# A change to a kernel

A Trainium2 kernel in raw Bass. Each change is traced through the code before it is run; then its result is given, and at the end why.

## The inputs

From the reference program:

~~~python
D_MODEL = 1024
BATCH = 1
SEQ = 512
DEPTH = 1
DEC_BATCH = 1
DEC_SEQ = 64
PAST_LEN = 512
CHUNK = 64
N_META = 16
QBLOCK = 128
EPS = 1e-6
D_SSM = 2 * D_MODEL
SSM_HEAD_DIM = 64
SSM_HEADS = D_SSM // SSM_HEAD_DIM
SSM_GROUPS = 8
SSM_HPG = SSM_HEADS // SSM_GROUPS
D_STATE = 128
CONV_W = 4
D_CONV = D_SSM + 2 * SSM_GROUPS * D_STATE
ATTN_HEADS = 16
ATTN_HEAD_DIM = 64
D_ATTN = ATTN_HEADS * ATTN_HEAD_DIM
D_FF = 2816
OFF_XBC = D_SSM
OFF_DT = OFF_XBC + D_CONV
OFF_Q = OFF_DT + SSM_HEADS
OFF_K = OFF_Q + D_ATTN
OFF_V = OFF_K + D_ATTN
OFF_F = OFF_V + D_ATTN
OFF_GS = OFF_F + ATTN_HEADS
OFF_GA = OFF_GS + D_MODEL
D_IN_PROJ = OFF_GA + D_MODEL
kernel_name = 'fox_ssd_gated_hybrid_stream'
~~~

The reference program's inputs, by name, type and shape:

~~~text
x_prompt: float32 [1, 512, 1024]
x_sample: float32 [1, 64, 1024]
cache_k: float32 [1, 1, 512, 16, 64]
cache_v: float32 [1, 1, 512, 16, 64]
cache_logf: float32 [1, 1, 512, 16]
state_ssm: float32 [1, 1, 32, 64, 128]
state_conv: float32 [1, 1, 3, 4096]
meta_tokens: float32 [16, 1024]
norm_ffn1: float32 [1, 1024]
ffn1_w_in: float32 [1, 1024, 5632]
ffn1_w_out: float32 [1, 2816, 1024]
norm_mix: float32 [1, 1024]
w_in: float32 [1, 1024, 11312]
conv_w: float32 [1, 4, 4096]
conv_b: float32 [1, 4096]
dt_bias: float32 [1, 32]
a_log: float32 [1, 32]
d_skip: float32 [1, 32]
f_bias: float32 [1, 16]
ssm_norm: float32 [1, 2048]
w_br_ssm: float32 [1, 2048, 1024]
w_br_attn: float32 [1, 1024, 1024]
w_out: float32 [1, 1024, 1024]
norm_ffn2: float32 [1, 1024]
ffn2_w_in: float32 [1, 1024, 5632]
ffn2_w_out: float32 [1, 2816, 1024]
norm_final: float32 [1024]
~~~

## The kernel

This version passes the check below. Parts that the changes do not touch are left out, as marked.

~~~python
from contextlib import ExitStack, contextmanager
import concourse.bass as bass
from concourse import mybir
F32 = mybir.dt.float32
F32R = mybir.dt.float32r
BF16 = mybir.dt.bfloat16
ALU = mybir.AluOpType
ACT = mybir.ActivationFunctionType
AX = mybir.AxisListType
P = 128
D = 1024
SAMPLE = 64
META = 16
SEQ = 512
PROMPT = META + SEQ
TOK = SAMPLE + PROMPT
PAST = 512
KT = D // P
FF = 2816
# ... lines 20 to 38 left out
TILES = 5
ROWS = [128, 128, 128, 128, TOK - 512]
HALF = TOK // 2
BANK = 512
PC_CONVW, PC_CONVB, PC_NORM, PC_SSMN, PC_STATE, PC_END = 0, 128, 160, 192, 208, 304
# ... lines 44 to 46 left out
CW = CP_ + PROMPT
CO = CW - 3
# ... lines 49 to 51 left out
DENSE = TOK - META
# ... lines 53 to 59 left out
    def up(self, k=1):
        self.n += k
        return self()
# ... lines 63 to 130 left out
    before = {6: [("rows", 1, 0)] * (g == 0)}
# ... lines 132 to 148 left out
    for at, piece in enumerate(pieces(duos)):
# ... lines 150 to 163 left out
    at = [step[1:3] for step in order].index((0, 2))
    return [("rows", 0, 1)] + order[:at] + [("cache",)] + order[at:]
def gates_window():
    order, half = [], 0
    for at, piece in enumerate(pieces(range(DUOS, DUOS + GATE_DUOS))):
# ... lines 169 to 181 left out
            order.append(("cache",))
        if at == 6:
            order.append(("stage", 0))
# ... lines 185 to 196 stand in the diff
LAST_STEPS = SSD_STEPS + gates_window()
def shared(n, c):
    return MID[n] == "q1" and c % 2 == 0
# ... lines 200 to 210 left out
    before = PAST if t == 0 else t * P - SAMPLE
# ... lines 212 to 214 left out
def fox_ssd_hybrid_kernel(nc, x_prompt, x_sample, cache_k, cache_v, cache_logf, state_ssm, state_conv,
# ... lines 216 to 221 left out
    with ctx:
        def sb(name, shape, dt=F32, scope=ctx):
            return scope.enter_context(nc.sbuf_tensor(name, shape, dt))
        def sem(name):
            return ctx.enter_context(nc.semaphore(name))
# ... lines 227 to 238 left out
        ones = sb("ones", [P, P])
# ... lines 240 to 247 left out
        epsb = sb("epsb", [P, 1])
        rcol = sb("rcol", [P, 16])
        ps = ctx.enter_context(nc.psum_tensor("ps", [P, 8 * BANK], F32))
        passed, met = sem("passed"), sem("met")
        def bank(b, n, rows=P, at=0):
            return ps[0:rows, b * BANK + at:b * BANK + at + n]
# ... lines 254 to 263 left out
        def ffn_buffers(scope, tag, names, tok):
            return {n: sb(n + tag, FFN_BUFFERS[n][0] + [tok], FFN_BUFFERS[n][1], scope) for n in names}
        with ExitStack() as s:
            F1 = ffn_buffers(s, "1", ("h", "rs", "full", "xbh", "xbl", "act", "ss"), TOK)
            xin = sb("xin", [P, TILES, D], F32, s)
            prow = sb("prow", [P, 3, P], F32, s)
        with ExitStack() as s:
            sb("t_behind_h", [P, KT + 3, TOK], F32, s)
            tcol = sb("tcol", [48, 8], F32, s)
            tx = sb("tx", [48, TOK], F32, s)
            tb = sb("tb", [48, TOK], F32, s)
            tsteps = sb("tsteps", [48, TOK], F32, s)
            tsum = sb("tsum", [48, TOK], F32, s)
            tdec = sb("tdec", [32, TOK], F32, s)
            tstack = sb("tstack", [P, TOK], F32, s)
            tcm = sb("tcm", [16, SAMPLE + META], F32, s)
            tcs = sb("tcs", [16, PAST + SAMPLE + META], F32, s)
            nb0 = sb("nb0", [16, 2, PAST + P], F32, s)
# ... lines 282 to 305 stand in the diff
                xdd = sb("xdd", [P, 2, 256], F32, g)
                xsk = sb("xsk", [P, 2, 256], F32, g)
                eb = sb("eb", [P, 4, P], F32, g)
# ... lines 309 to 320 left out
            with ExitStack() as g:
                bias = sb("bias", [P, 2, PAST + P + PROMPT], F32, g)
# ... lines 323 to 327 left out
                ktok = sb("ktok", [P, TILES, 256], F32, g)
# ... lines 329 to 331 left out
                rinv = sb("rinv", [P, 4], F32, g)
        with ExitStack() as s:
            sb("x_behind_z", [P, 19516], F32, s)
# ... lines 335 to 343 stand in the diff
        par_in, consts, par_T, par_ready = sem("par_in"), sem("consts"), sem("par_T"), sem("par_ready")
        raw_ready = [sem("raw_ready0"), sem("raw_ready1")]
        hi_ready, split_done, key_split = sem("hi_ready"), sem("split_done"), sem("key_split")
        cleared = sem("cleared")
        lin_out, act_free, dve_free = sem("lin_out"), sem("act_free"), sem("dve_free")
        gated, full_ready, xhi_ready, x_ready = sem("gated"), sem("full_ready"), sem("xhi_ready"), sem("x_ready")
# ... lines 350 to 356 stand in the diff
        heads_left, ssd_left = sem("heads_left"), sem("ssd_left")
        z_used, hist_ready = sem("z_used"), sem("hist_ready")
        tap0_ready, taps_done, tanh_ready, cv_done = sem("tap0_ready"), sem("taps_done"), sem("tanh_ready"), sem("cv_done")
        brow_in, sraw_in, sraw_T, sini_ready = sem("brow_in"), sem("sraw_in"), sem("sraw_T"), sem("sini_ready")
        dec_ready, cst_T, cst_ready, cst_out = sem("dec_ready"), sem("cst_T"), sem("cst_ready"), sem("cst_out")
        xb_T, xb_ready, cb_ready, cbm_ready = sem("xb_T"), sem("xb_ready"), sem("cb_ready"), sem("cbm_ready")
        seg_ready, e_ready, m_ready, xd_ready = sem("seg_ready"), sem("e_ready"), sem("m_ready"), sem("xd_ready")
        st_ready, s_ready, yo_ready, yd_ready = sem("st_ready"), sem("s_ready"), sem("yo_ready"), sem("yd_ready")
        y_used, yg_ready, sq_done, rv_ready = sem("y_used"), sem("yg_ready"), sem("sq_done"), sem("rv_ready")
        rt_ready, yn_ready, yT_T, yT_ready, yT_out = (sem(n) for n in ("rt_ready", "yn_ready", "yT_T", "yT_ready", "yT_out"))
        st_sample = sem("st_sample")
        sf_T, sto_ready, sto_out = sem("sf_T"), sem("sto_ready"), sem("sto_out")
        kc_in, vc_in, kc_T, kc_ready = sem("kc_in"), sem("vc_in"), sem("kc_T"), sem("kc_ready")
        ktok_T, ktok_ready, k_out, v_out = sem("ktok_T"), sem("ktok_ready"), sem("k_out"), sem("v_out")
        bias_in = [sem("bias_in0"), sem("bias_in1")]
        qk_ready, s_free, p_ready, p_T = (sem(n) for n in ("qk_ready", "s_free", "p_ready", "p_T"))
        pt_ready, pv_ready, o_ready, pz_ready = sem("pt_ready"), sem("pv_ready"), sem("o_ready"), sem("pz_ready")
        o_T, oT_ready, oT_out = sem("o_T"), sem("oT_ready"), sem("oT_out")
        stage_in = [sem("stage_in0"), sem("stage_in1")]
        fin_T, fin_ready, y_out = sem("fin_T"), sem("fin_ready"), sem("y_out")
# ... lines 377 to 387 left out
        X_MIX = KT + FF // P + 2 * KT
# ... lines 389 to 391 left out
        def _(sp):
# ... lines 393 to 442 left out
            def load_bias(i, hh):
                b, hd = hh % 2, i * 4 + hh
                for q in range(2):
                    sp.dma_start(bias[64 * q:64 * q + 64, b, 0:PAST + P],
                                 bias0_rows[bass.ds(hd, 1), q, :].to_broadcast([64, PAST + P])).then_inc(bias_in[b], 16)
# ... lines 448 to 456 left out
            def mid(now, steps):
                for step in flat(steps):
# ... lines 459 to 506 left out
                    elif kind == "leave":
# ... lines 508 to 512 left out
                        sp.sem_inc(heads_left, 1)
# ... lines 514 to 519 left out
            sp.wait_ge(t_act, 4)
# ... lines 521 to 525 left out
            sp.sem_inc(heads_left, 1)
# ... lines 527 to 545 left out
        def _(pool):
            chain = Count()
            def link(ins):
                ins.then_inc(gch, 1)
                pool.wait_ge(gch, chain.up())
# ... lines 551 to 563 left out
            pool.memset(ones[:, :], 1.0).then_inc(consts, 1)
# ... lines 565 to 577 left out
            pool.dma_start(h_spill, F1["h"][:, :, :].rearrange("p k t -> p (k t)")).then_inc(h_out, 16)
            for dst, src in ((clf[:, :, :], cache_logf[0, 0].rearrange("(a p) h -> p a h", p=P)),
                             (tcol[0:32, 0:1], dt_bias.rearrange("o h -> h o")),
# ... lines 581 to 587 stand in the diff
            pool.memset(nb0[:, 1, 0:PAST + SAMPLE], -NEG)
            pool.memset(nb0[:, 0, PAST + SAMPLE + META:], -NEG).then_inc(t_pool, 1)
            nsplit, hparts = Count(SPLITS_MIX), Count()
# ... lines 591 to 605 left out
                    ins.then_inc(split_done, 1)
            def mid(now, steps):
                for step in flat(steps):
# ... lines 609 to 620 stand in the diff
                            pool.wait_ge(yg_ready, now * 10 + (PRIMED + 5))
                        m, b = ROWS[t], (g + t) % 2
                        pool.wait_ge(act_free, freed(i, step[1], t))
                        settle()
                        link(pool.tensor_scalar(zt[0:m, b, :], zt[0:m, b, :], 1.0, None, ALU.add))
# ... lines 626 to 633 stand in the diff
                        hist = par[:, PC_STATE:PC_STATE + 96].rearrange("p (r t) -> p t r", r=3)
                        pool.memset(xp[:, :, CS_ + SAMPLE:CP_], 0.0)
                        pool.tensor_copy(xp[:, 0:2, 0:3], hist[:, bass.ds(i * 4 + 2 * g, 2), :])
                        pool.tensor_copy(xp[:, 2:3, 0:3], hist[:, bass.ds(i * 2 + (16 + g), 1), :])
                        pool.tensor_copy(xp[:, 3:4, 0:3], hist[:, bass.ds(i * 2 + (24 + g), 1), :]).then_inc(hist_ready, 1)
                    elif kind == "s1":
# ... lines 640 to 645 left out
                        for dst, src in ((xd, tokt[0:m, t, bass.ds(hs + 32, 4)]), (xdd, tokt[0:m, t, bass.ds(hs + 64, 4)]),
                                         (xsk, dsk[0:m, bass.ds(hs, 4)])):
                            last = pool.tensor_tensor(dst[0:m, b, :].rearrange("p (h c) -> p h c", h=4), xv,
                                                      src.unsqueeze(2).to_broadcast([m, 4, HD]), ALU.mult)
                        last.then_inc(xd_ready, 1)
                    elif kind == "fetch":
                        pool.wait_ge(ssd_left, i + 1)
                        settle()
                        pool.memset(pp[:, :, 0:SAMPLE], 0.0).then_inc(pz_ready, 1)
# ... lines 655 to 661 stand in the diff
                                .then_inc(stage_in[g], 16)
                            to += c1 - c0
            mid(0, FIRST_STEPS)
            pool.wait_ge(h_out, 16)
            pool.wait_ge(x_ready, X_MIX)
            link(pool.memset(qz[:, :, :], 0.0))
# ... lines 668 to 671 left out
            for src, t0 in ((os_spill, 0), (os_spill, KT)):
                with looped(pool, 4, [], []) as i:
                    for b in range(2):
                        pool.wait_ge(x_ready, i * 2 + (n + b - 1))
# ... lines 676 to 683 left out
            for k in range(KT):
                pool.wait_ge(x_ready, n + k + 1)
                to = 0
                for c0, c1 in KEPT:
                    pool.dma_start(G2["h"][:, k, to:to + c1 - c0], h_spill[:, k * TOK + c0:k * TOK + c1]).then_inc(h_back[k // 2], 16)
                    to += c1 - c0
        @block.scalar
        def _(act):
            st = Stream()
            chain, full, roots, scaled = Count(), Count(), Count(), Count()
# ... lines 694 to 696 left out
            def link(ins):
                ins.then_inc(ach, 1)
                act.wait_ge(ach, chain.up())
# ... lines 700 to 713 left out
            def square(m):
                if m >= 3:
                    act.wait_ge(sq_used, roots.n * (KT - 1) + m - 2)
                dst = G["ss"][:, :] if m == 0 else G["full"][:, m % 2, :]
                act.activation(dst, G["h"][:, m, :], ACT.Square).then_inc(sq_ready, 1)
            def root(b):
                act.wait_ge(ss_summed, roots.up())
                act.activation(in_quarters(G["rs"][:, :]), spare(b, half), ACT.Sqrt, scale=1.0 / D, bias=epsb[:, 0:1])\
                    .then_inc(root_ready, 1)
# ... lines 723 to 725 left out
            def ffn(slots, hh, b, last=False):
                def gate_duo(i, n):
                    st.out.up(2)
                    act.wait_ge(a_ready, full(PRIMED + 1))
                    act.activation(G["act"][:, :], G["act"][:, :], ACT.Silu).then_inc(gated, 1)
                    act.wait_ge(full_ready, full(PRIMED + 1))
                    act.activation(hh[:, bass.ds(i * 2 + n, 1), 0:2 * half], G["full"][:, n:n + 1, :], ACT.Copy).then_inc(xhi_ready, 1)
# ... lines 733 to 775 left out
            G = F1
# ... lines 777 to 795 left out
            for f in range(KT):
                act.wait_ge(lin_out, f + 1)
                upper_g(xah, f, NORM_FFN1, bank(4 + 2 * (f % 2), TOK))
                act.activation(G["h"][:, f, :], bank(4 + 2 * (f % 2), TOK), ACT.Copy).then_inc(act_free, 1)
            act.wait_ge(act_free, KT)
# ... lines 801 to 815 stand in the diff
                    t = k % 5
                    m, nb = ROWS[t], key_blocks(t)
                    act.wait_ge(p_T, i * JOBS + (k + 1))
                    if k >= 2:
                        act.wait_ge(pv_ready, i * JOBS + (k - 1))
                    act.activation(pt[:, k % 2, :].rearrange("p (b q) -> p b q", b=TILES)[:, 0:nb, 0:m],
                                   bank(6, TILES * P).rearrange("p (b q) -> p b q", b=TILES)[:, 0:nb, 0:m],
# ... lines 823 to 831 left out
            def mid(now, steps):
                for step in flat(steps):
# ... lines 834 to 838 left out
                    elif kind == "lin":
# ... lines 840 to 843 left out
                        if k == "z":
                            zb = (g + t) % 2
                            act.wait_ge(z_used, i * 10 + (PRIMED + 5 * g + t - 1))
                            if steps is FIRST_STEPS:
                                act.wait_ge(rs_ready, roots())
                                act.activation(zt[0:m, zb, :], bank(b, 256, m), ACT.Tanh, scale=rcol[0:m, 8 + t:9 + t])
                                act.activation(zr[0:m, zb, :], bank(b, 256, m), ACT.Copy, scale=rcol[0:m, t:t + 1]).then_inc(act_free, 1)
                            else:
                                act.activation(zt[0:m, zb, :], bank(b, 256, m), ACT.Tanh, scale=0.5)
                                act.activation(zr[0:m, zb, :], bank(b, 256, m), ACT.Copy).then_inc(act_free, 1)
# ... lines 854 to 861 stand in the diff
                            act.activation(xp[:, j, CP_:CP_ + HALF - SAMPLE], bank(b, HALF - SAMPLE, at=SAMPLE), ACT.Copy)
                            act.activation(xp[:, j, CP_ + HALF - SAMPLE:CW], bank(b + 1, HALF), ACT.Copy).then_inc(act_free, 1)
                        elif k == "v":
                            act.activation(vt[0:m, t, :], bank(b, 256, m), ACT.Copy).then_inc(act_free, 1)
                        elif k in ("q0", "q1"):
                            p = int(k == "q1")
                            act.activation(in_halves(qz[0:HD, 2 * p, :]), halves(b)[0:HD], ACT.Copy, scale=-SCALE)
                            act.activation(in_halves(qz[HD:P, 2 * p + 1, :]), halves(b)[HD:P], ACT.Copy, scale=-SCALE).then_inc(act_free, 1)
                        elif k == "gate":
# ... lines 871 to 873 left out
                            act.activation(out[:, HALF - META:], bank(b + 1, HALF), ACT.Tanh, scale=0.5).then_inc(act_free, 1)
# ... lines 875 to 877 left out
                        if t == OUTS[k] - 1:
                            st.duo.up()
                    elif kind == "rsrow":
# ... lines 881 to 889 stand in the diff
                    elif kind == "t2a":
                        act.wait_ge(t_dve, 2)
                        act.activation(tdec[:, :], tdec[:, :], ACT.Exp)
                        act.activation(tstack[96:128, :], tsum[0:32, :], ACT.Exp).then_inc(t_act, 1)
                    elif kind == "t4":
                        act.wait_ge(t_pe, 2)
                        tk = bank(6, TILES * P).rearrange("p (t c) -> p t c", t=TILES)
# ... lines 897 to 900 left out
                        act.activation(lft[0:80, 4, 0:48], lt[0:80, 4, 0:48], ACT.Copy).then_inc(t_act, 1)
                    elif kind == "prep":
# ... lines 903 to 905 left out
                        act.activation(sini[:, :], bank(6, 256), ACT.Copy).then_inc(sini_ready, 1)
# ... lines 907 to 909 left out
                        act.activation(dec[:, :, 4], brow[:, :, TOK - 1], ACT.Exp).then_inc(dec_ready, 1)
                    elif kind == "tap0":
# ... lines 912 to 916 left out
                        act.activation(cvt[:, j % 2, :], xp[:, j, 0:CO], ACT.Identity, scale=parh[:, bass.ds(col, 1)],
                                       bias=parh[:, bass.ds(col + PC_CONVB, 1)]).then_inc(tap0_ready, 1)
                    elif kind == "tanh":
# ... lines 920 to 922 left out
                        act.activation(th[:, :], cvt[:, j % 2, :], ACT.Tanh).then_inc(tanh_ready, 1)
                    elif kind == "cst":
                        act.wait_ge(cst_T, i * 2 + (PRIMED + g + 1))
                        if g == 0:
                            act.wait_ge(heads_left, i + 1)
# ... lines 928 to 930 left out
                    elif kind == "s1":
# ... lines 932 to 937 left out
                        act.activation(eb[0:m, :, 0:m], eb[0:m, :, 0:m], ACT.Exp).then_inc(e_ready, 1)
# ... lines 939 to 944 left out
                    elif kind == "s3a":
                        act.wait_ge(rv_ready, i * 2 + (g + 1))
                        act.activation(ssq[:, 0:4], ssq[:, 0:4], ACT.Sqrt)
                        act.activation(ssq[0:80, 4:5], ssq[0:80, 4:5], ACT.Sqrt).then_inc(rt_ready, 1)
                    elif kind == "s3":
                        for j, b in enumerate((6, 4)):
# ... lines 951 to 953 left out
                            act.activation(yT[:, j, :], bank(b, TOK), ACT.Copy,
                                           scale=par[:, bass.ds(i * 4 + (PC_SSMN + 2 * g + j), 1)]).then_inc(yT_ready, 1)
# ... lines 956 to 960 left out
                    elif kind == "enter":
                        act.wait_ge(ssd_left, i + 1)
                        for n in range(3):
                            act.wait_ge(ktok_T, i * 3 + (n + 1))
                            m, t1 = ROWS[2 * n], min(2 * n + 2, TILES)
                            act.activation(ktok[0:m, 2 * n:t1, :].rearrange("p t c -> p (t c)"), bank(4 + n, 256 * (t1 - 2 * n), m),
                                           ACT.Copy).then_inc(ktok_ready, 1)
                    elif kind == "cache":
                        for p in range(2):
                            act.wait_ge(kc_T, i * 2 + (p + 1))
                            act.activation(kcT[:, p, :], bank(7 - 3 * p, PAST), ACT.Copy).then_inc(kc_ready, 1)
                    elif kind == "leave":
                        for p in range(2):
                            act.wait_ge(o_T, i * 2 + (p + 1))
                            act.activation(oT[:, p, :], bank(4 + 2 * p, TOK), ACT.Copy).then_inc(oT_ready, 1)
                    elif kind == "oa":
# ... lines 977 to 979 left out
                        act.activation(G2["xbh"][:, g, :], G2["h"][:, g, :], ACT.Copy).then_inc(xhi_ready, 1)
# ... lines 981 to 1021 left out
            for f in range(KT):
# ... lines 1023 to 1025 left out
                act.activation(G["full"][:, f % 2, :], G["h"][:, f, :], ACT.Copy,
                               scale=par[:, PC_NORM + KT * NORM_FINAL + f:PC_NORM + KT * NORM_FINAL + f + 1]).then_inc(sc_ready, 1)
        @block.vector
        def _(dve):
            st = Stream()
            chain, full, xhi, nsplit = Count(), Count(), Count(), Count()
# ... lines 1032 to 1034 left out
            def link(ins):
                ins.then_inc(dch, 1)
                dve.wait_ge(dch, chain.up())
# ... lines 1038 to 1056 left out
                ins = dve.tensor_tensor(G["ss"][:, :], G["ss"][:, :], G["full"][:, m % 2, :], ALU.add)
# ... lines 1058 to 1073 left out
            def ffn(slots, hh, hl, last=False):
                def gate_duo(i, n):
                    rs = in_halves(G["rs"][:, :])
                    dve.wait_ge(lin_out, st.out.up())
                    dve.tensor_tensor(in_halves(G["act"][:, :]), halves(4 * n, half=half), rs, ALU.mult).then_inc(a_ready, 1)
                    dve.wait_ge(lin_out, st.out.up())
                    link(dve.tensor_tensor(in_halves(G["full"][:, n, :]), halves(4 * n + 2, half=half), rs, ALU.mult))
                    dve.wait_ge(gated, hid.up())
                    dve.tensor_tensor(G["full"][:, n, :], G["full"][:, n, :], G["act"][:, :], ALU.mult).then_inc(full_ready, 1)
                    full.up()
                    dve.wait_ge(full_ready, full(PRIMED))
# ... lines 1085 to 1124 left out
            roots, hid, squares, hparts = Count(), Count(), Count(), Count()
            dve.wait_ge(consts, 2)
            G = F1
# ... lines 1128 to 1136 left out
            dve.wait_ge(root_ready, roots.up())
# ... lines 1138 to 1140 left out
            dve.tensor_scalar(rcol[0:80, 12:13], rcol[0:80, 4:5], 0.5, None, ALU.mult).then_inc(rs_ready, 1)
# ... lines 1142 to 1145 left out
            def stage(i, n):
                k = n - 2
                if k >= 0:
# ... lines 1149 to 1152 left out
                    dve.tensor_scalar(otok[0:m, t, HD * hh:HD * hh + HD], bank(7, HD, m, at=256),
                                      rinv[0:m, k % 4:k % 4 + 1], None, ALU.mult).then_inc(o_ready, 1)
                if n < JOBS:
# ... lines 1156 to 1161 left out
                    bs = bias[0:m, hh % 2, 0:PAST + P] if t == 0 else bias[0:m, hh % 2, PAST + P:PAST + P + w]
                    dve.sem_inc(met, 1)
                    dve.tensor_tensor_reduce(out=scores(t), in0=bank(4, w, m, at=BANK - before), in1=bs, scale=1.0, scalar=LEAST,
                                             op0=ALU.add, op1=ALU.min, accum_out=mx[0:m, n % 4:n % 4 + 1]).then_inc(s_free, 1)
            def mid(now, steps):
                for step in flat(steps):
                    i, kind, g = now, step[0], step[1] if len(step) > 1 else 0
# ... lines 1169 to 1179 stand in the diff
                            dve.scalar_tensor_tensor(out=xal[:, k, :], in0=F1["full"][:, k % 2, :],
                                                     scalar=par[:, PC_NORM + KT * NORM_MIX + k:PC_NORM + KT * NORM_MIX + k + 1],
                                                     in1=xah[:, k, :].bitcast(F32), op0=ALU.mult, op1=ALU.subtract).then_inc(x_ready, 1)
                    elif kind == "t1":
                        dve.wait_ge(act_free, KT + 1)
                        dve.wait_ge(rsb_ready, 1)
                        link(dve.tensor_tensor(tx[:, :], tx[:, :], F1["rs"][0:48, :], ALU.mult))
                        link(dve.tensor_scalar(tx[:, :], tx[:, :], tcol[:, 0:1], tcol[:, 2:3], ALU.add, ALU.mult))
                        dve.scalar_tensor_tensor(out=tb[:, :], in0=tx[:, :], scalar=-1.0, in1=tx[:, :], op0=ALU.mult, op1=ALU.min)\
                            .then_inc(t_dve, 1)
                    elif kind == "t2":
                        dve.wait_ge(t_act, 2)
                        dve.tensor_scalar(tcol[0:32, 3:4], tcol[0:32, 4:5], -1.0, None, ALU.mult)
# ... lines 1193 to 1198 stand in the diff
                    elif kind == "t3":
                        dve.tensor_copy(tstack[0:32, :], tsum[0:32, :])
                        dve.tensor_copy(tstack[32:64, :], tx[0:32, :])
                        dve.wait_ge(t_act, 3)
                        dve.memset(tstack[96:128, SAMPLE:P], 0.0)
# ... lines 1204 to 1210 stand in the diff
                        dve.tensor_copy(nb0[:, 0, 0:PAST + SAMPLE + META], tcs[:, :])
                        dve.tensor_copy(nb0[:, 1, PAST + SAMPLE:], tsum[32:48, SAMPLE:P])
                        dve.tensor_copy(nbp[:, :], tsum[32:48, SAMPLE:]).then_inc(t_dve, 1)
# ... lines 1214 to 1239 left out
                            ins.then_inc(taps_done, 1)
                    elif kind == "conv":
                        i, j = now + step[3], step[2]
# ... lines 1243 to 1248 stand in the diff
                        ins.then_inc(cv_done, 1)
                    elif kind == "s1":
                        t = step[2]
                        m, tau, c = ROWS[t], 5 * g + t, t * P
                        if t == 0:
                            dve.wait_ge(brow_in, i * 32 + 16 * (g + 1))
                        if tau == 0:
                            dve.wait_ge(heads_left, i + 1)
# ... lines 1257 to 1261 left out
                    elif kind == "s1b":
# ... lines 1263 to 1265 left out
                        dve.tensor_tensor(cbm[0:m, 0:m], bank(5, m, m), mask01[0:m, min(t, 1), 0:m], ALU.mult).then_inc(cbm_ready, 1)
# ... lines 1267 to 1269 left out
                        dve.tensor_tensor(mb[0:m, tau % 2, :, 0:m], eb[0:m, :, 0:m],
                                          cbm[0:m, 0:m].unsqueeze(1).to_broadcast([m, 4, m]), ALU.mult).then_inc(m_ready, 1)
                    elif kind == "s2":
# ... lines 1273 to 1303 left out
                        dve.scalar_tensor_tensor(out=yg[0:m, t, :], in0=y1[0:m, :], scalar=0.5, in1=zs[0:m, g, t, :],
                                                 op0=ALU.mult, op1=ALU.mult).then_inc(yg_ready, 1)
# ... lines 1306 to 1330 left out
            G = G2
# ... lines 1332 to 1381 left out
        def _(pe):
            st = Stream()
            xr, full, hid, roots = Count(), Count(), Count(), Count()
# ... lines 1385 to 1390 left out
            def unit(slot, j, xh, xl, nk, b, before_last=None, between=lambda at: None, tiles_after=None):
                for k in range(nk):
                    if tiles_after is not None:
                        pe.wait_ge(x_ready, tiles_after + k + 1)
                    if before_last is not None and k == nk - 1:
                        before_last()
                    for w, x in ((wh, xh), (wh, xl), (wl, xh)):
                        for a in range(2):
                            ins = pe.matmul(bank(b + a, half), w[:, slot, k, j * P:(j + 1) * P], x[:, k, a * half:(a + 1) * half],
                                            start=(k == 0 and w is wh and x is xh), stop=(k == nk - 1 and w is wl))
                        if k == nk - 1 and w is wl:
                            ins.then_inc(lin_out, 1)
                        between(3 * k + (w is wl) + (x is xl or w is wl))
                st.out.up()
# ... lines 1405 to 1414 left out
            def sum_squares(b):
                pe.wait_ge(ss_ready, roots.up())
# ... lines 1417 to 1419 left out
                ins.then_inc(ss_summed, 1)
            def ffn(slots, xh, xl, hh, hl, sums, opening=lambda at: None):
                def gate_duo(s, n, tiles_after=None, a_between=lambda at: None, b_between=lambda at: None):
# ... lines 1423 to 1427 left out
                    pe.wait_ge(full_ready, full(PRIMED - 1))
                    unit(s, 1, xh, xl, KT, 4 * n + 2, between=b_between)
                    full.up()
                for t0, nt in THIRDS:
                    if t0 == 0:
# ... lines 1433 to 1436 left out
                        for n, s in enumerate(slots):
                            gate_duo(s, n, xr() - KT if n == 0 else None, hooks[n, 0], hooks[n, 1])
                            if n == n_at:
                                pe.wait_ge(root_ready, roots())
# ... lines 1441 to 1444 left out
                    with looped(pe, 2, st.all(), [2, 0, 0, 4, 0, 4]) as i:
                        for n, s in enumerate(slots):
                            duo_split()
                            for u in range(2):
                                pe.wait_ge(x_ready, xr() - 1)
                                pe.wait_ge(dve_free, st.dve(PRIMED - 1))
                                unit(s, u, hh, hl, nt, 2 * (2 * n + u),
                                     before_last=lambda: pe.wait_ge(x_ready, xr()))
# ... lines 1453 to 1456 left out
            G = F1
# ... lines 1458 to 1476 left out
            pe.wait_ge(par_ready, 1)
            xr.up(KT)
            ffn((0, 1), xah, xal, F1["xbh"], F1["xbl"], (1, 0, 11, 0), opening)
# ... lines 1480 to 1492 stand in the diff
                m, nb = ROWS[t], key_blocks(t)
                pe.wait_ge(pt_ready, i * JOBS + (k + 1))
# ... lines 1495 to 1543 left out
            def mid(i, steps):
                for step in steps:
# ... lines 1546 to 1548 left out
                    elif kind == "lin":
                        n, t = step[1], step[2]
                        def between(now, within=step[4]):
# ... lines 1552 to 1568 left out
                    elif kind == "rsrow":
                        pe.wait_ge(rs_ready, roots())
# ... lines 1571 to 1574 left out
                        ins.then_inc(rsb_T, 1)
                    elif kind == "clf":
                        pe.wait_ge(t_in, 16 * 4)
                        pe.wait_ge(rsb_ready, 1)
# ... lines 1579 to 1581 left out
                    elif kind == "t4":
                        pe.wait_ge(t_dve, 3)
                        pe.wait_ge(t_act, 3)
# ... lines 1585 to 1603 left out
                    elif kind == "s1":
# ... lines 1605 to 1614 left out
                        pe.matmul(bank(5, m, m), cv[:, 2, c], cv[:, 3, c], start=True, stop=True).then_inc(cb_ready, 1)
# ... lines 1616 to 1685 left out
            for xh, xl in ((G["xbh"], G["xbl"]), (xah, xal), (G["xbh"], G["xbl"]), (xah, xal)):
                xr.up(KT)
                for n, s in enumerate((1, 0, 1, 0)):
                    duo_split()
                    for u in range(2):
                        pe.wait_ge(dve_free, st.dve(PRIMED - 1))
                        unit(s, u, xh, xl, KT, 2 * (2 * (n % 2) + u), tiles_after=xr() - KT if n == u == 0 else None)
                        st.dve.up()
            xr.up(KT)
            ffn((1, 0), G["xbh"], G["xbl"], xah, xal, (0, 1, 2, 4))
            pe.wait_ge(ss_ready, roots.up())
            for t in range(TILES):
                m = DENSE_ROWS[t]
# ... lines 1699 to 1705 stand in the diff
                    pe.wait_ge(fin_ready, f - 3)
                for t in range(TILES):
                    m = DENSE_ROWS[t]
                    ins = turn(bank(2 * (f % 4), P, m, at=t * P), G["full"][:, f % 2, t * P:t * P + m])
# ... lines 1710 to 1732 left out
~~~

## The check

Each version is built for the chip and then run in the instruction-level simulator with its race detector on. The run must end, and the outputs must be finite and agree with the reference within bounds. A version can fail by a data race, a semaphore race, a deadlock, NaN or inf, wrong values, a read of memory that it has not written, or a refusal by the build. The simulator fills memory that was never written with NaN and refuses most reads of bytes that still belong to an earlier tile. The race detector takes semaphore waits and drains, with what follows from them, as order. Queue order serves between TensorE's matmuls and transposes, except in the row-tile case below; on another engine it does not order a compute instruction's write after an earlier compute instruction's read, whatever the distance. It also counts as data races, when nothing orders them, two engines on one PSUM bank and 32-partition quadrant, reads included; two matmuls from different row tiles of one tiling mode into one bank and quadrant; and two Pool instructions in which different Q7 cores both read or both write the same 16 partitions, the cores being counted from each operand's start partition. A wait on an engine's compute instruction covers its earlier compute instructions. Most reads of SBUF or PSUM bytes last written under another tensor's name are refused, padding included.

## Change 1, to the kernel above

~~~diff
--- before.py
+++ after.py
@@ -185,12 +185,13 @@
         order.append(piece[:4] + (tuple(inner),))
     assert half == 2 * STAGES
     return with_splits(order)
-OPENING = {(0, 0): ((20, ("rsrow",)),),
-           (0, 1): ((2, ("norm", 0)), (4, ("t1",)), (10, ("norm", 1)), (16, ("norm", 2))),
-           (0, 2): ((2, ("norm", 3)), (12, ("norm", 4)), (20, ("t1a",))),
-           (0, 3): ((2, ("norm", 5)), (10, ("t2",)), (12, ("clf",)), (14, ("norm", 6)), (20, ("t2a",))),
-           (0, 4): ((2, ("norm", 7)), (10, ("norm", 8)), (12, ("t3",))),
-           (1, 0): ((12, ("t4",)),)}
+OPENING = {(0, 0): ((14, ("rsrow",)),),
+           (0, 1): ((0, ("t1",)), (8, ("norm", 0)), (16, ("norm", 1))),
+           (0, 2): ((0, ("t1a",)), (4, ("norm", 2)), (12, ("norm", 3))),
+           (0, 3): ((0, ("t2",)),),
+           (0, 4): ((0, ("norm", 4)), (6, ("norm", 5)), (12, ("norm", 6)), (18, ("norm", 7))),
+           (1, 0): ((0, ("norm", 8)), (4, ("t2b",)), (6, ("t2a",)), (9, ("clf",)), (12, ("t3",))),
+           (2, 0): ((5, ("t4",)),)}
 FIRST_STEPS = [("rows", 0, 0)] + first_pieces(0, lambda n, t: OPENING.get((n, t), ()))
 SSD_STEPS = ssd_window([3, 4, 5], 0) + ssd_window([6, 7, 8, 9], 1)
 LOOP_STEPS = SSD_STEPS + heads_window()
@@ -282,24 +283,23 @@
             nbp = sb("nbp", [16, PROMPT], F32, s)
             clf = sb("clf", [P, 4, 16], F32, s)
             lft = sb("lft", [P, TILES, 64], F32, s)
-            one16 = sb("one16", [16, PAST], F32, s)
         with ExitStack() as s:
+            cvt = sb("cvt", [P, 2, CO], F32, s)
+            th = sb("th", [P, CO], F32, s)
             qz = sb("qz", [P, 4, TOK], F32, s)
             kT = sb("kT", [P, 2, TOK], F32, s)
             vt = sb("vt", [P, TILES, 256], F32, s)
             kcT = sb("kcT", [P, 2, PAST], F32, s)
             vc = sb("vc", [P, 4, 256], F32, s)
+            cv = sb("cv", [P, 4, TOK], F32, s)
+            brow = sb("brow", [P, 4, TOK], F32, s)
             xp = sb("xp", [P, 4, CW], F32, s)
-            cvt = sb("cvt", [P, 2, CO], F32, s)
-            th = sb("th", [P, CO], F32, s)
-            brow = sb("brow", [P, 4, TOK], F32, s)
-            dec = sb("dec", [P, 4, TILES], F32, s)
-            sini = sb("sini", [P, 256], F32, s)
             zt = sb("zt", [P, 2, 256], F32, s)
             zr = sb("zr", [P, 2, 256], F32, s)
             zs = sb("zs", [P, 2, TILES, 256], F32, s)
+            dec = sb("dec", [P, 4, TILES], F32, s)
+            sini = sb("sini", [P, 256], F32, s)
             sraw = sb("sraw", [P, 2, P], F32, s)
-            cv = sb("cv", [P, 4, TOK], F32, s)
             with ExitStack() as g:
                 xbt = sb("xbt", [P, 2, 384], F32, g)
                 xd = sb("xd", [P, 2, 256], F32, g)
@@ -335,9 +335,10 @@
             xuh = sb("xuh", [P, KT, TOK], F32R, s)
             xul = sb("xul", [P, KT, TOK], F32R, s)
         with ExitStack() as s:
-            G2 = ffn_buffers(s, "2", ("xbh", "full", "act", "rs"), DENSE)
+            G2 = ffn_buffers(s, "2", ("xbh", "full", "act", "rs", "ss"), DENSE)
+            sb("gates_behind_heads", [P, 1178], F32, s)
             gates = sb("gates", [P, 2 * KT, DENSE], F32, s)
-            G2.update(ffn_buffers(s, "2", ("h", "xbl", "ss"), DENSE))
+            G2.update(ffn_buffers(s, "2", ("h", "xbl"), DENSE))
             ytok = gates[:, 0:9, :].rearrange("p a b -> p (a b)")[:, 0:TILES * D].rearrange(
                 "p (t c) -> p t c", t=TILES)
         x_in = sem("x_in")
@@ -350,7 +351,7 @@
         sq_ready, sq_used, ss_ready, ss_summed = sem("sq_ready"), sem("sq_used"), sem("ss_ready"), sem("ss_summed")
         root_ready, rs_ready, a_ready, sc_ready = sem("root_ready"), sem("rs_ready"), sem("a_ready"), sem("sc_ready")
         hi_part = sem("hi_part")
-        rsb_T, rsb_ready, odd_ready = sem("rsb_T"), sem("rsb_ready"), sem("odd_ready")
+        rsb_T, rsb_ready = sem("rsb_T"), sem("rsb_ready")
         h_out, h_back = sem("h_out"), [sem("h_back%d" % n) for n in range(KT // 2)]
         dch, ach, gch = sem("dch"), sem("ach"), sem("gch")
         t_pool, t_dve, t_act, t_pe, t_in, t_out = (sem("t_" + n) for n in ("pool", "dve", "act", "pe", "in", "out"))
@@ -581,7 +582,6 @@
                              (tcol[32:48, 0:1], f_bias.rearrange("o h -> h o")),
                              (tcol[0:32, 1:2], a_log.rearrange("o h -> h o"))):
                 pool.dma_start(dst, src).then_inc(t_in, 16)
-            pool.memset(one16[:, :], 1.0)
             pool.memset(tcol[0:32, 2:3], 1.0)
             link(pool.memset(tcol[32:48, 2:3], -1.0))
             pool.memset(tcol[:, 3:4], -1.0)
@@ -609,12 +609,6 @@
                     i, kind, g = now, step[0], step[1] if len(step) > 1 else 0
                     if kind == "split":
                         split_quarter(1 - MID_SLOT[g], step[2], split_cols(g), shared(g, step[2]))
-                    if kind == "norm":
-                        if g < KT and g % 2:
-                            pool.wait_ge(rsb_ready, 1)
-                            if g >= 2:
-                                pool.wait_ge(x_ready, X_MIX - KT + g - 1)
-                            pool.tensor_tensor(F1["full"][:, 1, :], F1["h"][:, g, :], F1["rs"][:, :], ALU.mult).then_inc(odd_ready, 1)
                     if kind == "lin" and MID[g] == "z":
                         i, t, g = now + step[3], step[2], g // 3
                         if t == 0 and step[3]:
@@ -626,8 +620,6 @@
                         pool.tensor_tensor(zs[0:m, g, t, :], zt[0:m, b, :], zr[0:m, b, :], ALU.mult).then_inc(z_used, 1)
                     elif kind == "lin" and MID[g] == "x" and step[2] == 0:
                         i, g = now + step[3], g // 3
-                        if steps is FIRST_STEPS:
-                            pool.wait_ge(heads_left, 1)
                         pool.wait_ge(taps_done, i * 8 + (PRIMED + 4 * g))
                         pool.wait_ge(cst_T, i * 2 + (PRIMED + g))
                         settle()
@@ -655,7 +647,7 @@
                     elif kind == "stage":
                         pool.wait_ge(heads_left, 4 + g)
                         settle()
-                        k0, k1 = ((0, 5), (5, KT))[g]
+                        k0, k1 = ((0, 3), (3, KT))[g]
                         to = 0
                         for c0, c1 in KEPT:
                             pool.dma_start(G2["h"][:, k0:k1, to:to + c1 - c0], oa_spill[k0:k1, :, c0:c1].rearrange("j p t -> p j t"))\
@@ -801,15 +793,14 @@
             ffn((0, 1), F1["xbh"], 0)
             split(1, st.out())
             st.duo.up()
+            act.wait_ge(ss_summed, roots.up())
+            act.activation(rcol[:, 0:4], bank(7, 4, at=504), ACT.Sqrt, scale=1.0 / D, bias=epsb[:, 0:1])
+            act.activation(rcol[0:80, 4:5], bank(7, 1, 80, at=508), ACT.Sqrt, scale=1.0 / D, bias=epsb[0:80, 0:1]).then_inc(root_ready, 1)
             act.wait_ge(t_pool, 1)
             act.wait_ge(t_in, 64)
             act.wait_ge(lin_out, st.out.up())
             act.activation(in_halves(tx[:, :]), halves(0, 48), ACT.Copy).then_inc(act_free, 1)
             st.act.up()
-            act.activation(tcol[0:32, 4:5], tcol[0:32, 1:2], ACT.Exp).then_inc(t_act, 1)
-            act.wait_ge(ss_summed, roots.up())
-            act.activation(rcol[:, 0:4], bank(7, 4, at=504), ACT.Sqrt, scale=1.0 / D, bias=epsb[:, 0:1])
-            act.activation(rcol[0:80, 4:5], bank(7, 1, 80, at=508), ACT.Sqrt, scale=1.0 / D, bias=epsb[0:80, 0:1]).then_inc(root_ready, 1)
             def stage(i, n):
                 k = n - 1
                 if 0 <= k < JOBS:
@@ -854,8 +845,6 @@
                         elif k in ("x", "bc"):
                             j = t + (2 if k == "bc" else 0)
                             if j == 0:
-                                if steps is FIRST_STEPS:
-                                    act.wait_ge(heads_left, 1)
                                 act.wait_ge(taps_done, i * 8 + (PRIMED + 4 * g))
                                 act.wait_ge(cst_T, i * 2 + (PRIMED + g))
                             act.activation(xp[:, j, CS_:CS_ + SAMPLE], bank(b, SAMPLE), ACT.Copy)
@@ -881,9 +870,10 @@
                         act.wait_ge(rsb_T, 1)
                         act.activation(F1["rs"][:, :], bank(4, TOK), ACT.Copy).then_inc(rsb_ready, 1)
                     elif kind == "norm" and g < KT:
-                        act.wait_ge(odd_ready if g % 2 else sc_ready, g // 2 + 1)
+                        act.wait_ge(sc_ready, g + 1)
                         upper_g(xah, g, NORM_MIX, F1["full"][:, g % 2, :])
                     elif kind == "t1a":
+                        act.activation(tcol[0:32, 4:5], tcol[0:32, 1:2], ACT.Exp).then_inc(t_act, 1)
                         act.wait_ge(t_dve, 1)
                         link(act.activation(tb[:, :], tb[:, :], ACT.Exp))
                         act.activation(tb[:, :], tb[:, :], ACT.Ln, bias=ones[0:48, 0:1]).then_inc(t_act, 1)
@@ -1169,11 +1159,11 @@
                     if kind == "half" and g % 2 == 0:
                         stage(i, g // 2)
                     elif kind == "norm":
-                        if g < KT and g % 2 == 0:
+                        if g < KT:
                             dve.wait_ge(rsb_ready, 1)
                             if g >= 2:
                                 dve.wait_ge(x_ready, X_MIX - KT + g - 1)
-                            dve.tensor_tensor(F1["full"][:, 0, :], F1["h"][:, g, :], F1["rs"][:, :], ALU.mult).then_inc(sc_ready, 1)
+                            dve.tensor_tensor(F1["full"][:, g % 2, :], F1["h"][:, g, :], F1["rs"][:, :], ALU.mult).then_inc(sc_ready, 1)
                         if g:
                             k = g - 1
                             dve.wait_ge(xhi_ready, xhi.up())
@@ -1193,6 +1183,7 @@
                         link(dve.scalar_tensor_tensor(out=tx[:, :], in0=tx[:, :], scalar=0.0, in1=tb[:, :], op0=ALU.max, op1=ALU.add))
                         link(dve.tensor_scalar(tsteps[:, :], tx[:, :], tcol[:, 3:4], None, ALU.mult))
                         link(dve.tensor_tensor_scan(tsum[:, :], scanm[:, :], tsteps[:, :], 0.0, ALU.mult, ALU.add))
+                    elif kind == "t2b":
                         for n, (c0, c1) in enumerate(CHUNKS):
                             ins = dve.tensor_scalar(tdec[:, c0:c1], tsum[0:32, c0:c1], -1.0, tsum[0:32, c1 - 1:c1], ALU.mult, ALU.add)
                         ins.then_inc(t_dve, 1)
@@ -1204,7 +1195,7 @@
                         dve.tensor_tensor(tstack[64:96, :], tdec[:, :], tx[0:32, :], ALU.mult).then_inc(t_dve, 1)
                         link(dve.tensor_copy(tcm[:, :], tsum[32:48, 0:SAMPLE + META]))
                         dve.wait_ge(t_pe, 1)
-                        link(dve.tensor_tensor_scan(tcs[:, 0:PAST], one16[:, :], bank(5, PAST, 16), tcm[:, SAMPLE + META - 1:SAMPLE + META],
+                        link(dve.tensor_tensor_scan(tcs[:, 0:PAST], ones[0:16, 0:1].to_broadcast([16, PAST]), bank(5, PAST, 16), tcm[:, SAMPLE + META - 1:SAMPLE + META],
                                                     ALU.mult, ALU.add))
                         dve.tensor_scalar(tcs[:, PAST:PAST + SAMPLE], tcm[:, 0:SAMPLE], tcs[:, PAST - 1:PAST], None, ALU.add)
                         link(dve.tensor_copy(tcs[:, PAST + SAMPLE:], tcm[:, SAMPLE:]))
@@ -1243,6 +1234,8 @@
                         dve.wait_ge(tanh_ready, i * 8 + (4 * g + j + 1))
                         if j == 0:
                             dve.wait_ge(yd_ready, i * 10 + (PRIMED + 5 * g))
+                            if steps is FIRST_STEPS:
+                                dve.wait_ge(heads_left, 1)
                         for c0, c1, to in ((0, SAMPLE, 0), (CP_ - CS_, CO, SAMPLE)):
                             ins = dve.scalar_tensor_tensor(out=cv[:, j, to:to + c1 - c0], in0=th[:, c0:c1], scalar=1.0,
                                                            in1=cvt[:, j % 2, c0:c1], op0=ALU.add, op1=ALU.mult)
@@ -1480,13 +1473,15 @@
             xr.up(KT)
             duo_split()
             pe.wait_ge(dve_free, st.dve(PRIMED - 3))
-            unit(0, 0, xuh, xul, KT, 0, tiles_after=xr() - KT)
+            def token_sums(at):
+                if at == 17:
+                    pe.wait_ge(ss_ready, roots.up())
+                    for t in range(TILES):
+                        m = ROWS[t]
+                        ins = pe.matmul(bank(7, 1, m, at=504 + t), F1["ss"][:, t * P:t * P + m], ones[:, 0:1], start=True, stop=True)
+                    ins.then_inc(ss_summed, 1)
+            unit(0, 0, xuh, xul, KT, 0, tiles_after=xr() - KT, between=token_sums)
             st.act.up()
-            pe.wait_ge(ss_ready, roots.up())
-            for t in range(TILES):
-                m = ROWS[t]
-                ins = pe.matmul(bank(7, 1, m, at=504 + t), F1["ss"][:, t * P:t * P + m], ones[:, 0:1], start=True, stop=True)
-            ins.then_inc(ss_summed, 1)
             xr.up(KT)
             def give(i, k):
                 hh, t = k // 5, k % 5
@@ -1699,7 +1694,7 @@
                 ins = pe.matmul(bank(7, 1, m, at=504 + t), G["ss"][:, t * P:t * P + m], ones[:, 0:1], start=True, stop=True)
             ins.then_inc(ss_summed, 1)
             for f in range(KT):
-                pe.wait_ge(sc_ready, KT // 2 + f + 1)
+                pe.wait_ge(sc_ready, KT + f + 1)
                 if f == 3:
                     pe.wait_ge(root_ready, roots())
                 if f >= 4:
~~~

### Trace

1. Hunks in order.
- `OPENING`: steps `norm`, `t1`, `t1a`, `t2`, `clf`, `t3` move; a new `t2b` appears; `t4` goes from (1,0) to (2,0).
- Buffers: `one16` goes. `cvt` and `th` move to the front of the working scope, `cv` and `brow` go before `xp`, and `dec` and `sini` go behind `zs`.
- `G2`: `ss` moves ahead, a 1178-column filler is added, and `h` shifts.
- `odd_ready` is removed; Pool no longer norms odd tiles. The `heads_left` 1 waits leave Pool and ACT at x.
- `stage` splits its tiles 3/5.
- ACT: `rcol` roots come before the `tx` copy; the `tcol` Exp moves into `t1a`.
- DVE: all norms, `t2b`, a broadcast `ones` in the scan, and a `heads_left` 1 wait in `conv`.
- PE: `token_sums` runs inside the unit; the final `sc_ready` base becomes KT.

2. Norm chain. DVE norm g writes `full[:, g % 2]`. For g=2 it waits `x_ready >= X_MIX - 8 + 1`, which is the xal write of tile 0, made in step norm 1. That write waited `xhi_ready`, so ACT's read of `full[:,0]` was over. For g=7 the wait is X_MIX-2, from xal 5 in norm 6. ACT waits `sc_ready >= g + 1`: 1..8. The final part then starts at 9, and `KT + f + 1` gives 9. Counts agree.

3. The small chain. `t_act`: Exp in `t1a` gives 1, Ln gives 2, `t2a` 3, `t4` 4. `t_dve`: `t1` 1, `t2b` 2, `t3` 3. DVE `t2` waits `t_act` 2, which covers the Exp of `tcol` column 4. ACT `t2a` waits `t_dve` 2 and comes after `t2b` in the list. `t3` waits `t_act` 3 and `t_pe` 1 from `clf` at slot 9, before slot 12. `t4` in (2,0) needs `t_dve` 3 from (1,0). No cycle appears in these lines.

4. Moved roots. Does ACT's wait on `ss_summed` before `tx` block PE? PE emits the sums at `at == 17` of the same unit, whose outputs go to banks 0 and 1; the sums go to bank 7. `ss_ready` follows DVE's last sum of the squares, and those need the final h rather than this unit. One wait, one `roots.up()`: `between` reaches 17 once, since 3k+2 at k=5 is 17 and 3k+(0..2) is unique. Each sum is a complete group with start and stop. Nothing stalls.

5. The scan operand `ones[0:16, 0:1].to_broadcast([16, PAST])` is an SBUF tensor of 1.0 starting at partition 0, written by Pool's memset, and DVE waited `consts` 2. The other data operand is in PSUM, so only one PSUM tensor input is taken. Legal.

6. Layout in fp32 columns, TOK=592. F1: h 0..4736, rs to 5328, full to 6512, then xbh; `t_behind_h` is likewise 11*592 = 6512. The t-buffers follow: tcol 6520, tx 7112, tb 7704, tsteps 8296, tsum 8888, tdec 9480, tstack 10072, tcm 10152, tcs 10744, nb0 12024, nbp 12552, clf 12616, lft 12936.
Working scope, padding between buffers left out, with CO taken as 595 (3+64+3+528-3): cvt 0..1190, th to 1785, qz to 4153, kT 5337, vt 6617, kcT 7641, vc 8665, cv 11033, brow 13401, xp 15793, zt 16305, zr 16817, zs 19377, dec 19397, sini 19653, sraw 19909.

7. Is dropping `heads_left` 1 at x sound for xp? xp is 13401..15793 and lft ends at 12936, so it misses the t-buffers. It lies on F1's xbl; PE had finished that before the later z outputs, and Pool's z step waits `act_free`, ACT's waits `lin_out`. Closed. cv at 8665..11033 does sit on tsum through nb0, and the added DVE wait in `conv` serves it.

8. zt, zr and zs (15793..19377) are written during the z duo. `x_behind_z` puts xuh at 19516, still being read, so there is no touch. F1 ss is summed before the roots that ACT itself waited for. sini (19397..19653) and sraw reach over xuh's start; the lines that load sraw are left out, so this stays undecided.

9. cvt and th now occupy 0..1785, the place of h tiles 0 to 3. Who still reads h? DVE norms 0..3: ACT waited on `sc_ready` for each, so those are ordered. Then Pool's `pool.dma_start(h_spill, F1["h"][...]).then_inc(h_out, 16)`, a DMA reading all of h. The printed wait is `pool.wait_ge(h_out, 16)`, after `mid(0, FIRST_STEPS)` and just before the qz memset, the first old user of h's columns.

10. Is cvt written inside FIRST_STEPS? The new lines in `conv` say `if steps is FIRST_STEPS: dve.wait_ge(heads_left, 1)`, so conv runs there. conv reads th and cvt, which ACT wrote in `tap0` and `tanh`: `act.activation(cvt[:, j % 2, :], xp[:, j, 0:CO], ...)`. So tap 0 of j=0 writes columns 0..595 before Pool reaches its `h_out` wait.

11. Could another edge order the spill's read before that write? ACT's removed `heads_left` wait at j == 0 was its one printed link to SP at that point. `hist_ready` covers Pool's compute instructions, but the Trainium skill (DMA: Bandwidth & Descriptors) makes only the full completion semaphore say a DMA is done; Pool's later instructions prove nothing about it. DVE's `heads_left` wait stands in conv, behind tap0 and tanh of j=0. Lines 912 to 916 of tap0 are left out. In the old layout cvt was at 9272..10462, away from h, so no h_out wait was needed there. No printed line closes this one.

12. Remaining places. G2: 13*576 = 7488, +1178 = 8666, just behind vc's end at 8665; gates to 17882, h from there. Tiles 0..2 end at 19610, below 19909 where the heads scope starts, so the 3/5 split matches. SP's `t_act` 4 wait now hangs on t4 in (2,0). Whether SP has issued duo 2's weights first is in left-out lines.

13. Weighing. The strongest finding is ACT's cvt and th writes over h while the spill DMA has no printed order with them: a DMA read against an engine write. It would be reported at the first tap0 whatever the actual timing. A hang through SP's order and the sini/xuh overlap are lesser, unseen risks. The forecast is a data race.

Verdict before the run: it fails with a data race (chance of passing: 30 in 100).

### Result

The version passed the check. It also gave the right result on a Trainium2 chip.

## Why change 1 passed

A near version failed with a data race:

~~~text
RaceCondition: Single-core race (core 0)
WRITE(cv) without proper synchronization with prior op READ(tsum) that updates t_out to 16, but this WRITE only waited on t_out >= 0. The prior op is SDMA packets on HWDGE queue of SP (qSPDynamicHW) engines 0,1,2,3,4,5,6,7,8,9,10,11,12,13,14,15 (#76 on engine 0).
Prior Instruction I-283 :  SP DMACopy wait:S[t_dve]>=4 out=[dt.float32@acs_rows_set:[[592, 32], [1, 592]]] in=[dt.float32@tsum_set:[[592, 32], [1, 592]]] queue=qSPDynamicHW mode=Copy oob_is_err=True cce_op=AluOpType.bypass single_packet=False ant_dge_precooked=True  update:S[t_out]+=16
[cut]
~~~

From that version to this one:

~~~diff
--- before.py
+++ after.py
@@ -336,7 +336,8 @@
             xul = sb("xul", [P, KT, TOK], F32R, s)
         with ExitStack() as s:
-            G2 = ffn_buffers(s, "2", ("xbh", "full", "act", "rs"), DENSE)
+            G2 = ffn_buffers(s, "2", ("xbh", "full", "act", "rs", "ss"), DENSE)
+            sb("gates_behind_heads", [P, 1178], F32, s)
             gates = sb("gates", [P, 2 * KT, DENSE], F32, s)
-            G2.update(ffn_buffers(s, "2", ("h", "xbl", "ss"), DENSE))
+            G2.update(ffn_buffers(s, "2", ("h", "xbl"), DENSE))
             ytok = gates[:, 0:9, :].rearrange("p a b -> p (a b)")[:, 0:TILES * D].rearrange(
                 "p (t c) -> p t c", t=TILES)
@@ -647,5 +648,5 @@
                         pool.wait_ge(heads_left, 4 + g)
                         settle()
-                        k0, k1 = ((0, 5), (5, KT))[g]
+                        k0, k1 = ((0, 3), (3, KT))[g]
                         to = 0
                         for c0, c1 in KEPT:
@@ -1234,4 +1235,6 @@
                         if j == 0:
                             dve.wait_ge(yd_ready, i * 10 + (PRIMED + 5 * g))
+                            if steps is FIRST_STEPS:
+                                dve.wait_ge(heads_left, 1)
                         for c0, c1, to in ((0, SAMPLE, 0), (CP_ - CS_, CO, SAMPLE)):
                             ins = dve.scalar_tensor_tensor(out=cv[:, j, to:to + c1 - c0], in0=th[:, c0:c1], scalar=1.0,
~~~

The place most easily broken is `cv`, moved by this change. Taking CO = 595 and leaving padding out, as the trace did, `cv` begins at column 8665 of the working scope. `tsum` occupies 8296 to 8888, so `cv[:, 0]` covers about its last 220 columns. SP still copies `tsum` to `acs_rows_set` by DMA.

The change also removes the `heads_left` waits of Pool and ACT at x. In their place it puts `if steps is FIRST_STEPS: dve.wait_ge(heads_left, 1)` before DVE's first write of `cv`. SP gives that count by `sp.sem_inc(heads_left, 1)`.

The near version lacks exactly this wait. Its message names WRITE(cv) against READ(tsum) by I-283, with the write having waited only on `t_out >= 0`. The other differing lines lay out G2 and split the stage, and touch neither buffer of the message. The passing run shows that the wait supplies the missing order, likely through SP's own wait on `t_out`.

The deciding rule is a skill page's, and the message agrees: the read of a DMA issued from SP is over for another engine only once a completion semaphore that covers it has been waited on, directly or through a chain.

The trace in hindsight. Step 6 placed `cv` over `tsum`, and step 7 named the DVE wait that serves it, rightly. Step 3 miscounted `t_dve`: `t3` raises it twice, to 3 at `tstack` and to 4 at `nbp`, and I-283 in the message waits for that 4; the order it found for `t4` still holds. Steps 9 to 11 and 13 went wrong: they held that nothing printed orders the `h_spill` read before ACT writes `cvt`, since Pool waits `h_out` only after the window.

The search went through `h_out`, `heads_left` and `hist_ready`, but passed over `t_in`. Pool issues `pool.dma_start(h_spill, ...)` first and then four DMAs on the same queue with `.then_inc(t_in, 16)`. ACT runs `act.wait_ge(t_in, 64)` before the `tx` copy, hence before every `tap0`. 4 × 16 = 64 is their full count. The DMA page says that on SWDGE all 16 engines post the increment, and that a later descriptor's completion means earlier ones in that queue have finished reading. The spill only reads `h`, so that wait likely closes the hazard. Step 11's claim that only the spill's own full semaphore would do was too strict for a read.

To carry over. When a buffer is moved over one that a DMA still reads, list the waits on the writing engine before its first write, including waits for the full count of later DMAs of the same SWDGE queue, which cover the earlier reads.
